# A change to a kernel

A Trainium2 kernel in Tile. Each change is traced through the code before it is run; then its result is given, and at the end why.

## The inputs

From the reference program:

~~~python
D_MODEL = 1024
BATCH = 1
SEQ = 512
DEPTH = 2
CTX_LEN = 256
GRID_W = 64
N_EVEN = (DEPTH + 1) // 2
N_ODD = DEPTH // 2
EPS = 1e-6
M_HEADS = 4
M_HEAD_DIM = D_MODEL // M_HEADS
M_WIDTH = M_HEADS * M_HEAD_DIM
M_CHUNK = 128
M_CONV = 3
P_WINDOWS = (2, 4, 8, 16)
P_GROUPS = len(P_WINDOWS)
P_GROUP_DIM = D_MODEL // P_GROUPS
P_WIDTH = P_GROUPS * P_GROUP_DIM
AB_WIDTH = M_WIDTH + P_WIDTH
N_GATE = 4 * M_HEADS
GATE_OFF = 5 * M_WIDTH + 2 * P_WIDTH
AB_IN = GATE_OFF + N_GATE
A_HEADS = 16
A_KV_HEADS = 4
A_GROUP = A_HEADS // A_KV_HEADS
A_HEAD_DIM = D_MODEL // A_HEADS
A_WIDTH = A_HEADS * A_HEAD_DIM
A_KV_WIDTH = A_KV_HEADS * A_HEAD_DIM
A_WINDOW = 128
A_BLOCK = 128
A_BAND = A_BLOCK + 2 * A_WINDOW
ROPE_BASE = 10000.0
C_IN = 2 * A_WIDTH + 2 * A_KV_WIDTH
kernel_name = 'hybrid_mlstm_pool_swa_diffusion_trunk'
f32 = jnp.float32
_drawn_inputs = setup_inputs
def setup_inputs(seed: int = 0) -> dict:
    key = jax.random.key(seed)
    ks = jax.random.split(key, 20)
    nrm = lambda k, shape, s: jax.random.normal(k, shape, f32) * s
    kg = jax.random.split(ks[9], 2)
    i_bias = nrm(kg[0], (N_EVEN, 2, M_HEADS), 0.1)
    f_bias = jnp.linspace(3.0, 6.0, M_HEADS, dtype=f32) + nrm(kg[1], (N_EVEN, 2, M_HEADS), 0.1)
    return {
        'x': nrm(ks[0], (BATCH, SEQ, D_MODEL), 1.0),
        'c': nrm(ks[1], (BATCH, D_MODEL), 1.0),
        'ctx': nrm(ks[2], (BATCH, CTX_LEN, D_MODEL), 1.0),
        'c_ctx': nrm(ks[3], (D_MODEL,), 1.0),
        'w_mod': nrm(ks[4], (DEPTH, D_MODEL, 3 * D_MODEL), 0.5 * D_MODEL ** -0.5),
        'b_mod': nrm(ks[5], (DEPTH, 3 * D_MODEL), 0.01),
        'g_pre': 1.0 + nrm(ks[6], (DEPTH, D_MODEL), 0.02),
        'g_post': 1.0 + nrm(ks[7], (DEPTH, D_MODEL), 0.02),
        'ab_w_in': nrm(ks[8], (N_EVEN, D_MODEL, AB_IN), D_MODEL ** -0.5),
        'ab_b_gate': jnp.stack([i_bias, f_bias], axis=2).reshape(N_EVEN, N_GATE),
        'ab_conv': nrm(ks[10], (N_EVEN, M_CONV, 2 * M_WIDTH), M_CONV ** -0.5),
        'ab_mnorm': 1.0 + nrm(ks[11], (N_EVEN, M_WIDTH), 0.02),
        'ab_pool_w': nrm(ks[12], (N_EVEN, P_GROUPS, P_GROUP_DIM, P_GROUP_DIM), P_GROUP_DIM ** -0.5),
        'ab_pool_scale': 1.0 + nrm(ks[13], (N_EVEN, P_WIDTH), 0.02),
        'ab_w_out': nrm(ks[14], (N_EVEN, AB_WIDTH, D_MODEL), AB_WIDTH ** -0.5),
        'c_w_in': nrm(ks[15], (N_ODD, D_MODEL, C_IN), D_MODEL ** -0.5),
        'c_sink': nrm(ks[16], (N_ODD, A_HEADS), 1.0),
        'c_w_out': nrm(ks[17], (N_ODD, A_WIDTH, D_MODEL), A_WIDTH ** -0.5),
    }
def setup_inputs(seed=0):
    import zlib
    import numpy as np
    out = dict(_drawn_inputs(seed))
    spreads = {}
    factors = {'g_pre': 3.705, 'g_post': 7.055, 'ab_mnorm': 22.064, 'ab_pool_scale': 8.0, 'c_sink': 64.0}
    for name, (base, spread) in spreads.items():
        noise = np.random.default_rng([zlib.crc32(name.encode()), seed]).standard_normal(out[name].shape)
        drawn = base * np.exp(spread * noise) if base else spread * noise
        out[name] = __import__('jax').numpy.asarray(drawn.astype(out[name].dtype))
    for name, factor in factors.items():
        out[name] = (out[name] * factor).astype(out[name].dtype)
    return out
~~~

## The kernel

This version passes the check below. Parts that the changes do not touch are left out, as marked.

~~~python
from contextlib import ExitStack
import numpy as np
import concourse.bass as bass
import concourse.tile as tile
from concourse import mybir
from concourse.masks import make_identity
from concourse._compat import with_exitstack
F32 = mybir.dt.float32
F32R = mybir.dt.float32r
AF = mybir.ActivationFunctionType
ALU = mybir.AluOpType
AX = mybir.AxisListType
PSUM = bass.MemoryType.PSUM
DRAM = bass.MemoryType.DRAM
P = 128
D = 1024
KT = D // P
NX = 512
NC = 256
T = NX + NC
NT = T // P
H = 4
DH = 256
# ... lines 24 to 80 left out
WSB = 3
GG = (3.0, 1.0, 1.5, 2.0, 2.5)
VK = (8, 8, 8)
HF = 0
C1 = 0
F0 = 2
# ... lines 87 to 103 stand in the diff
KVH = 4
AD = 64
BIG_POS = 60.0
def f32(ap):
    return ap.bitcast(F32)
@with_exitstack
def tile_trunk(ctx: ExitStack, tc: tile.TileContext, x, c, ctx_in, c_ctx, w_mod, b_mod, g_pre, g_post,
# ... lines 111 to 113 left out
    V, S, G, PE, SY = nc.vector, nc.scalar, nc.gpsimd, nc.tensor, nc.sync
# ... lines 115 to 117 left out
    cst = ctx.enter_context(tc.tile_pool(name="cst", bufs=1))
    dram = ctx.enter_context(tc.tile_pool(name="dram", bufs=1, space=DRAM))
# ... lines 120 to 131 left out
    def split(src, hi, lo, hi_eng="a", lo_eng=None):
        if hi_eng == "a":
            S.copy(hi, src)
        elif hi_eng == "g":
            G.tensor_copy(hi, src)
        else:
            V.tensor_copy(hi, src)
        (lo_eng or V).tensor_tensor(lo, src, f32(hi), op=ALU.subtract)
    def ko(ins):
        tc.keep_in_program_order(ins)
    def rstd_from(ssq, n, width, pool, name):
        r = pool.tile([P, width], F32, tag="rs_" + name, name="rs_" + name)
        G.tensor_scalar(r, ssq, 1.0 / n, EPS, op0=ALU.mult, op1=ALU.add)
        r2 = pool.tile([P, width], F32, tag="rr_" + name, name="rr_" + name)
        G.tensor_tensor(r2, r, mhalf[:, 0:width], op=ALU.pow)
        return r2
    cv = cst.tile([P, 144], F32, name="cv")
    cs = cst.tile([P, 2, KT], F32, name="cs")
    A = [cst.tile([P, KT, 2], F32, name=f"A{l}") for l in range(2)]
    Bm = [cst.tile([P, KT, 2], F32, name=f"B{l}") for l in range(2)]
    b1 = [cst.tile([P, KT], F32, name=f"b1_{l}") for l in range(2)]
    mn4 = cst.tile([P, KT], F32, name="mn4")
    ps2 = cst.tile([P, KT], F32, name="ps2")
# ... lines 155 to 165 left out
    WG = 256 + NGATE
    KH = KT // 2
    ggd = [dram.tile([1, D], F32, name=f"ggd{i}") for i in range(3)]
    ysp = [dram.tile([P, T], F32, name=f"ysp{i}") for i in range(8)]
    yp_d = [dram.tile([P, 8, P], F32, name=f"yp{t}") for t in range(NT)]
    part_d = [dram.tile([P, D], F32, name=f"part{t}") for t in range(NT)]
    qk_d = {(n_, h): dram.tile([P, 2, T], F32, name=f"{n_}d{h}") for n_ in "qk" for h in range(H)}
# ... lines 173 to 179 stand in the diff
        return ps0.tile([P, 512], F32, tag=tag, name=nm)
    bias_d = gp.tile([P, NT, 2, H], F32, name="bias_d")
    bias_a = gp.tile([P, NT, 2, H], F32, name="bias_a")
    bias_f = gp.tile([P, NT, 2, H], F32, name="bias_f")
    em = gp.tile([P, NT, 2, H], F32, name="em")
    qv = gp.tile([P, NT, 2, H], F32, name="qv")
    msk = [gp.tile([P, P], F32, name=f"msk{d}") for d in range(2)]
    qdr = dram.tile([NT, 2, H, P], F32, name="qdr")
# ... lines 188 to 195 stand in the diff
    wp = wps.enter_context(tc.tile_pool(name="wp", bufs=6, side="right", reuse_waits="tile"))
    later = []
    def load_p(his, los, i, col0, nm):
        ws = wp.tile([P, 2, 256], F32, tag="ws", name=f"ws_{nm}{i}", bufs=WSB)
        hi = wp.tile([P, 2, WG], F32R, tag="whi", name=f"whi_{nm}{i}")
        lo = wp.tile([P, 2, WG], F32R, tag="wlo", name=f"wlo_{nm}{i}")
# ... lines 202 to 205 left out
    def split_next():
        ws, hi, lo = later.pop(0)
        ko(S.copy(hi, ws))
        ko(V.tensor_tensor(lo, ws, f32(hi), op=ALU.subtract))
# ... lines 210 to 213 left out
    def first_mm(kt, i, tiles=range(NT)):
        hx, ww = ((hhi, 0), (hhi, 1), (hlo, 0))[i]
# ... lines 216 to 220 left out
    with ExitStack() as st0:
        sp = st0.enter_context(tc.tile_pool(name="start", bufs=1, side="right", reuse_waits="tile"))
# ... lines 223 to 301 left out
            ssq = sp.tile([P, 1], F32, tag="ssq", name=f"ssq{t}", bufs=3)
# ... lines 303 to 322 left out
        scale, turned = [], []
# ... lines 324 to 407 left out
    sc_pool = dn.enter_context(tc.tile_pool(name="S", bufs=1, reuse_waits="tile"))
    Sc = [[sc_pool.tile([P, 4, HT], F32R, name=f"S{i}{s_}") for s_ in "hl"] for i in (1, 2, 3)]
    br = dn.enter_context(tc.tile_pool(name="br", bufs=AHEAD, reuse_waits="tile"))
# ... lines 411 to 452 left out
        hi = br.tile([P, 4, 256], F32R, tag="bh", name=f"bh{i}")
        lo = br.tile([P, 4, 256], F32R, tag="bl", name=f"bl{i}")
        S.copy(hi, s_)
        G.tensor_tensor(lo, s_, f32(hi), op=ALU.subtract)
# ... lines 457 to 490 left out
        acc = big(tag, f"v0{gi}").rearrange("p (t c) -> p t c", c=512)
# ... lines 492 to 500 left out
        vs2 = wp.tile([P, 2, DH], F32, tag="ws", name=f"vs0{gi}", bufs=WSB)
# ... lines 502 to 510 left out
            s_make(2)
            produce()
    s_make(3)
# ... lines 514 to 530 stand in the diff
        return evp.tile([P, 2, W_P], F32R, tag="w", name=nm, bufs=3)
    def pool_consts(g):
        SY.dma_start(ivt, inv_cnt[g:g + 1, :].to_broadcast([P, WU]))
# ... lines 534 to 536 left out
    def conv(kind, h, fl):
        ci = (0 if kind == "q" else 8) + 2 * h
        t_ = f32(wide(f"cv_{kind}{h}"))[:, :, 0:WU]
# ... lines 540 to 546 left out
    dd = {}
    def windows(g, up):
# ... lines 549 to 559 left out
        V.tensor_tensor(df, df, ivt.unsqueeze(1).to_broadcast([P, 2, WU]), op=ALU.mult)
# ... lines 561 to 563 left out
        G.tensor_tensor(dl, df, f32(dh), op=ALU.subtract)
        dd[g] = dh, dl
    def silu_flat(g, fl):
# ... lines 567 to 586 stand in the diff
        av = acc[:, 0:768].rearrange("p (t c) -> p t c", c=256)
        if add is not None:
            V.tensor_tensor(t_, av, add[:, 0:768].rearrange("p (t c) -> p t c", c=256), op=ALU.add)
# ... lines 590 to 596 stand in the diff
            g_ = f32(wide(f"rowg_{nm}"))[:, 0, 0:768].rearrange("p (t c) -> p t c", c=256)
            S.activation(g_, av, AF.Tanh, scale=0.5)
            V.scalar_tensor_tensor(t_, g_, 1.0, av, op0=ALU.add, op1=ALU.mult)
# ... lines 600 to 602 left out
    def stream():
        tx, ty = "X", "Y"
        for c_, pair in enumerate(PAIRS):
            (k1, h1), (k2, h2) = pair
            by_row = k1 in "voz"
            X, Y, Z = (None,) * 3
            if k1 == "g":
                pool_consts(h1)
            for p in range(7):
# ... lines 612 to 619 left out
                first, last = p in (0, 1, 3), p in (3, 5, 6)
                ah, al = AOPS[p]
                bh, bl = bops[7 * c_ + p]
# ... lines 623 to 628 stand in the diff
                                             start=(first and j != 1 and k == 0 and i == 0),
                                             stop=(last and k == 3 and i == 2), skip_group_check=True))
                            yield 0.36
# ... lines 632 to 640 left out
                av = acc[:, 0:768].rearrange("p (m c) -> p m c", c=HT) if by_row else col_view(acc)
                if p in (0, 1, 2):
                    kt_ = evp.tile([P, 2, HT], F32, tag=f"p{p}", name=f"p{p}_{c_}")
                    S.copy(kt_, av)
                    if p == 0:
                        p1 = kt_
                    elif p == 1:
# ... lines 648 to 654 stand in the diff
                    fl2 = lambda x_: x_.rearrange("p m c -> p (m c)")
                    if p == 3:
                        row_quad(k1, h1, 0, acc, fl2(p1), f"{c_}a")
# ... lines 658 to 676 left out
                elif p == 6:
                    S.copy(flat[0][:, :, X_A], av[:, :, 0:NX - HT])
                    S.copy(flat[0][:, :, X_B], av[:, :, NX - HT:HT])
                    if k1 == "q":
# ... lines 681 to 687 stand in the diff
    owed = [0.0]
    def run(us):
        owed[0] += us
# ... lines 691 to 699 left out
        G.affine_select(msk[d], msk[d], pattern=[[-1 if d == 0 else 1, P]], compare_op=ALU.is_ge, fill=NEG,
                        base=0, channel_multiplier=1 if d == 0 else -1)
    with ExitStack() as stg:
        gt = stg.enter_context(tc.tile_pool(name="gtmp", bufs=1, side="right", reuse_waits="tile"))
# ... lines 704 to 714 left out
        S.activation(nt_, nt_, AF.Ln, bias=one_c)
# ... lines 716 to 720 left out
        for w, src in enumerate((li, lf)):
# ... lines 722 to 764 left out
        V.tensor_tensor(bias_a, bt, mc, op=ALU.subtract)
        av = bias_a.rearrange("p (c e) d h -> p c e d h", e=2)
# ... lines 767 to 774 left out
        V.tensor_tensor(qv, qv, li, op=ALU.add)
# ... lines 776 to 783 left out
    with ExitStack() as stm:
        mp = stm.enter_context(tc.tile_pool(name="mp", bufs=2, side="right", reuse_waits="tile"))
# ... lines 786 to 833 left out
        side, begun = [], []
# ... lines 835 to 847 left out
    while run(10.0):
        pass
    while mixes:
# ... lines 851 to 894 stand in the diff
                if d == 1 and not odd:
                    segs.append(((t + 1) * P, (t + 2) * P, bias_d))
                if isx:
                    near = (t < 2) if d == 0 else (t >= 2)
                    if near:
                        segs.append((NX, T, bias_a))
                    else:
# ... lines 902 to 912 stand in the diff
            i = 0
            for m in range(2):
                for a_, b_ in ((0, 0), (0, 1), (1, 0)):
                    for a, e_ in (((0, NX), (NX, T)) if isx else ((NX, T),)):
# ... lines 917 to 944 stand in the diff
                turned[h, t] = (at.tile([P, NT, P], F32R, tag="sh", name=f"sh{h}{t}"),
                                at.tile([P, NT, P], F32R, tag="sl", name=f"sl{h}{t}"))
# ... lines 947 to 1083 stand in the diff
        for i in parts:
            ws = wp.tile([P, 2, 256], F32, tag="ws", name=f"ws_{nm}{i}", bufs=WS1)
            pl, sfx = (wp, "") if pool is None else (pool, f"{nm}{i}")
            hi = pl.tile([P, 2, 256], F32R, tag="whi" + sfx, name=f"whi_{nm}{i}")
            lo = pl.tile([P, 2, 256], F32R, tag="wlo" + sfx, name=f"wlo_{nm}{i}")
# ... lines 1089 to 1095 left out
    h1p = r1.enter_context(tc.tile_pool(name="h1p", bufs=1, reuse_waits="tile"))
    h1h = [h1p.tile([P, KT, P], F32R, name=f"h1h{t}") for t in range(4)]
    h1l = [h1p.tile([P, KT, P], F32R, name=f"h1l{t}") for t in range(4)]
    wp = r1.enter_context(tc.tile_pool(name="wp1", bufs=WR1, reuse_waits="tile"))
    r1c = ctx.enter_context(ExitStack())
    wkv = r1c.enter_context(tc.tile_pool(name="wkv", bufs=1, reuse_waits="tile"))
    h1cp = r1c.enter_context(tc.tile_pool(name="h1cp", bufs=1, reuse_waits="tile"))
# ... lines 1103 to 1105 left out
    fc = fcs.enter_context(tc.tile_pool(name="fc", bufs=1, reuse_waits="tile"))
    gg = [fc.tile([P, D], F32, name=f"gg{i}") for i in range(2)]
    fx = fcs.enter_context(tc.tile_pool(name="fx", bufs=2, reuse_waits="tile"))
# ... lines 1109 to 1113 left out
        ssq = fx.tile([P, 1], F32, tag="ssq", name=f"ssqo{t}")
        S.activation(junk, acc, AF.Square, accum_out=ssq)
        r = rstd_from(ssq, D, 1, fx, "f")
        V.scalar_tensor_tensor(junk, acc, r, gg[w_], op0=ALU.mult, op1=ALU.mult)
        V.tensor_tensor(xr, junk, xr, op=ALU.add)
# ... lines 1119 to 1121 left out
        ssq = fx.tile([P, 1], F32, tag="ssq", name=f"sq{t}")
        S.activation(jk, xr, AF.Square, accum_out=ssq)
# ... lines 1124 to 1146 left out
    with ExitStack() as sto:
        op_ = sto.enter_context(tc.tile_pool(name="op", bufs=2, side="right", reuse_waits="tile"))
        po = sto.enter_context(tc.tile_pool(name="po", bufs=3, space=PSUM, reuse_waits="tile"))
        src, fin = {}, {}
        for gi, tiles in enumerate(((0, 1, 2), (3, 4, 5))):
            ny = len(tiles) * P
            accs = [po.tile([P, D], F32, tag="po", name=f"po{t}") for t in tiles]
# ... lines 1154 to 1156 left out
                    ws = op_.tile([P, D], F32, tag="ows", name=f"ows{gi}{k}", bufs=2)
                    SY.dma_start(ws, w_out[0, k * P:(k + 1) * P, :])
                    ys = op_.tile([P, 384], F32, tag="oys", name=f"oys{gi}{k}")
                    SY.dma_start(ys[:, 0:ny], ysp[k][:, c0:c0 + ny])
                    whi = op_.tile([P, D], F32R, tag="owh", name=f"owh{gi}{k}")
                    wlo = op_.tile([P, D], F32R, tag="owl", name=f"owl{gi}{k}")
                    yhi = op_.tile([P, 384], F32R, tag="oyh", name=f"oyh{gi}{k}")
# ... lines 1164 to 1191 left out
    with ExitStack() as sta:
        ap = sta.enter_context(tc.tile_pool(name="ap", bufs=2, side="right", reuse_waits="tile"))
        psM = sta.enter_context(tc.tile_pool(name="psM", bufs=1, space=PSUM, reuse_waits="tile"))
        psf = sta.enter_context(ExitStack())
        psF = psf.enter_context(tc.tile_pool(name="psF", bufs=1, space=PSUM, reuse_waits="tile"))
# ... lines 1197 to 1204 left out
        def open_rope():
            nonlocal apr, cosb, sinb
            stk = sta.enter_context(ExitStack())
            apr = stk.enter_context(tc.tile_pool(name="apr", bufs=2, side="right", reuse_waits="tile"))
# ... lines 1209 to 1245 left out
            tp = psM.tile([P, 512], F32, tag="tp", name=f"trk{t}", bufs=2)
# ... lines 1247 to 1261 left out
                ws = stage.tile([P, 512], F32, tag="ws", name=f"wos{k}{j}", bufs=sb)
# ... lines 1263 to 1288 left out
        psS = sta.enter_context(tc.tile_pool(name="psS", bufs=2, space=PSUM, reuse_waits="tile"))
        psE = sta.enter_context(tc.tile_pool(name="psE", bufs=1, space=PSUM, reuse_waits="tile"))
        r1c.close()
        aprs.close()
        woe = sta.enter_context(tc.tile_pool(name="woe", bufs=1, side="right", reuse_waits="tile"))
        for k in range(NE):
            load_wo(k, woe, wp, NE, WS1)
        apq = sta.enter_context(tc.tile_pool(name="apq", bufs=2, side="right", reuse_waits="tile"))
        ogp = sta.enter_context(tc.tile_pool(name="ogp", bufs=1, side="right", reuse_waits="tile"))
        og = [ogp.tile([P, KT, P], F32, name=f"og{i}") for i in range(4)]
        ap2 = sta.enter_context(tc.tile_pool(name="ap2", bufs=2, side="right", reuse_waits="tile"))
# ... lines 1300 to 1310 left out
            def __init__(self, g, i):
                self.g, self.i, self.nm = g, i, f"{g}{i}"
                self.keys = key_tiles(i)
                self.n = len(self.keys) * P
                self.mx = ap2.tile([P, 4], F32, tag="mx", name="mx" + self.nm)
                self.den = ap2.tile([P, 4], F32, tag="dn", name="dn" + self.nm)
                self.ps, self.hl, self.pv = [], [], None
# ... lines 1318 to 1329 left out
                pS = psS.tile([P, 512], F32, tag="S", name="S" + nm)
# ... lines 1331 to 1342 left out
                    es = ap2.tile([P, 4], F32, tag="es", name="es" + self.nm)
# ... lines 1344 to 1347 left out
            def turn(self, j):
                tp = psM.tile([P, 512], F32, tag="tp", name=f"pt{self.nm}{j}", bufs=2)
                for hh in range(4):
                    ko(PE.transpose(tp[:, hh * P:(hh + 1) * P], self.ps[hh][:, j * P:(j + 1) * P], ident))
                ph_ = ap2.tile([P, 512], F32R, tag="ph", name=f"ph{self.nm}{j}", bufs=LAG + 1)
                pl_ = ap2.tile([P, 512], F32R, tag="pl", name=f"pl{self.nm}{j}", bufs=LAG + 1)
                split(tp, ph_, pl_)
                self.hl.append((ph_, pl_))
            def values(self, j):
                if j == 0:
                    self.pv = psM.tile([P, 512], F32, tag="pv", name="pv" + self.nm)
                for pi, pp_ in enumerate(self.hl[j]):
                    ko(PE.matmul(self.pv, vS[:, self.keys[j], self.g, :], pp_, start=(j == 0 and pi == 0),
                                 stop=(j == len(self.keys) - 1 and pi == 1)))
# ... lines 1362 to 1365 left out
                tg = psM.tile([P, 512], F32, tag="tp", name="tg" + self.nm, bufs=2)
# ... lines 1367 to 1371 left out
            def close(self):
                g, pvv = self.g, self.pv.rearrange("p (j e q) -> p j e q", e=2, q=P)
                ot = ap2.tile([P, 2, P], F32, tag="ot", name="ot" + self.nm)
                S.copy(ot[0:64], pvv[64:128, :, 0, :])
                S.copy(ot[64:128], pvv[0:64, :, 1, :])
                V.tensor_tensor(ot[0:64], pvv[0:64, :, 0, :], ot[0:64], op=ALU.add)
                V.tensor_tensor(ot[64:128], pvv[64:128, :, 1, :], ot[64:128], op=ALU.add)
                (G if g < OGG else V).tensor_tensor(og[self.i][:, 2 * g:2 * g + 2, :], self.gt, ot, op=ALU.mult)
# ... lines 1380 to 1390 left out
                tp = psM.tile([P, 512], F32, tag="tp", name=f"trq{g}{t0}", bufs=2)
# ... lines 1392 to 1411 left out
                        zts[g] = apq.tile([P, 4, 256], F32, tag="zt", name=f"zt{g}")
                hi, lo = loaded[c_]
                acc = psM.tile([P, 512], F32, tag="acc", name=f"acc1{kind}{g}{t0}", bufs=2).rearrange("p (t c) -> p t c", c=256)
# ... lines 1415 to 1454 left out
                acc = psM.tile([P, 512], F32, tag="acc", name=f"fin{i}{b}{n}", bufs=2)[:, 0:w]
# ... lines 1456 to 1484 left out
        def pump():
            while len(prepped) < len(parts):
                p = parts[len(prepped)]
                if p not in ready or len(prepped) - sum(("o",) + q in done for q in parts) >= 2:
                    break
                out_prep(*p)
                prepped.append(p)
# ... lines 1492 to 1522 left out
        waiting = []
        atts = [(int(a[0]), int(a[1])) for a in ORD.split()]
        prev = None
        fill, credit = None, 0.0
        need(("q", 0, 0))
        for _ in range(PRE):
# ... lines 1529 to 1574 left out
        for _ in fill:
# ... lines 1576 to 1623 left out
~~~

## The check

Each version is built for the chip and then run in the instruction-level simulator with its race detector on. The run must end, and the outputs must be finite and agree with the reference within bounds. A version can fail by a data race, a semaphore race, a deadlock, NaN or inf, wrong values, a read of memory that it has not written, or a refusal by the build. The simulator fills memory that was never written with NaN and refuses most reads of bytes that still belong to an earlier tile. Tile gives a tile its slot at its first write; tiles of one tag take their slots in the order in which the code first writes them, while other ready work may be reordered; a deadlock over slots is found when the kernel is built. The race detector takes semaphore waits and drains, with what follows from them, as order. Queue order serves between TensorE's matmuls and transposes, except in the row-tile case below; on another engine it does not order a compute instruction's write after an earlier compute instruction's read, whatever the distance. It also counts as data races, when nothing orders them, two engines on one PSUM bank and 32-partition quadrant, reads included; two matmuls from different row tiles of one tiling mode into one bank and quadrant; and two Pool instructions in which different Q7 cores both read or both write the same 16 partitions, the cores being counted from each operand's start partition. A wait on an engine's compute instruction covers its earlier compute instructions. Most reads of SBUF or PSUM bytes last written under another tensor's name are refused, padding included.

## Change 1, to the kernel above

~~~diff
--- before.py
+++ after.py
@@ -87,17 +87,23 @@
 YS = 1.2
 SIDE = 4
 WINDOWS = (2, 4, 8, 16)
-PAIRS = ((('q', 0), ('k', 0)), (('g', 3), ('u', 3)), (('q', 1), ('k', 1)), (('o', 0), ('z', 0)),
+PAIRS = ((('q', 0), ('k', 0)), (('g', 3), ('u', 3)), (('o', 0), ('z', 0)), (('q', 1), ('k', 1)),
          (('g', 2), ('u', 2)), (('o', 1), ('z', 1)), (('q', 2), ('k', 2)), (('g', 1), ('u', 1)),
-         (('v', 2), ('v', 3)), (('q', 3), ('k', 3)), (('o', 2), ('z', 2)), (('g', 0), ('u', 0)),
-         (('o', 3), ('z', 3)))
+         (('o', 2), ('z', 2)), (('q', 3), ('k', 3)), (('g', 0), ('u', 0)), (('o', 3), ('z', 3)),
+         (('v', 2), ('v', 3)))
 HT = 384
 AHEAD = 5
 EB = 3
-GRUN = (4.0, 3.0, 4.0, 4.0)
+GRUN = (8.0, 4.0, 4.0, 4.0)
 SIDE_US = 2.6
 WB = 3
-FILL = (1.0, 0.8, 0.6, 6.0)
+FILL = (0.5, 1.4, 1.4, 1.4, 9.0, 0.0)
+FSTART = 1
+YTB = 1
+OTB = 5
+EBB = 4
+LAGT = 2
+W0S = 3
 PAD = 8
 GRID_W = 64
 AH = 16
@@ -173,7 +179,8 @@
     row_d = {(n_, h): dram.tile([P, NT, DH], F32, name=f"{n_}d{h}") for n_ in "voz" for h in range(H)}
     l0 = ctx.enter_context(ExitStack())
     gp = l0.enter_context(tc.tile_pool(name="gates", bufs=1, reuse_waits="tile"))
-    ps0 = l0.enter_context(tc.tile_pool(name="ps0", bufs=1, space=PSUM, reuse_waits="tile"))
+    pss = l0.enter_context(ExitStack())
+    ps0 = pss.enter_context(tc.tile_pool(name="ps0", bufs=1, space=PSUM, reuse_waits="tile"))
     def big(tag, nm):
         return ps0.tile([P, 1024], F32, tag=tag, name=nm)
     def bank(tag, nm):
@@ -188,8 +195,10 @@
     dn = ctx.enter_context(ExitStack())
     rr = dn.enter_context(tc.tile_pool(name="rr", bufs=6, reuse_waits="tile"))
     hp_pool = dn.enter_context(tc.tile_pool(name="hT", bufs=1, reuse_waits="tile"))
-    hhi = [hp_pool.tile([P, T], F32R, name=f"hhi{k}") for k in range(KT)]
-    hlo = [hp_pool.tile([P, T], F32R, name=f"hlo{k}") for k in range(KT)]
+    hhi, hlo = [], []
+    for k in range(KT):
+        hhi.append(hp_pool.tile([P, T], F32R, name=f"hhi{k}"))
+        hlo.append(hp_pool.tile([P, T], F32R, name=f"hlo{k}"))
     wps = ctx.enter_context(ExitStack())
     rawp = wps.enter_context(tc.tile_pool(name="rawp", bufs=1, side="right", reuse_waits="tile"))
     raw = [rawp.tile([P, 4, T], F32, name=f"raw{b}") for b in range(2)]
@@ -514,17 +523,18 @@
     produce()
     wps.close()
     ev = ctx.enter_context(ExitStack())
+    eva = ev.enter_context(tc.tile_pool(name="eva", bufs=1, side="right", reuse_waits="tile"))
     evp = ev.enter_context(tc.tile_pool(name="ev", bufs=1, side="right", reuse_waits="tile"))
     W_P = PAD + NX + PAD + NC + PAD
     WU = NX + PAD + NC
     flat = []
     for i in range(2):
-        fl = evp.tile([P, 2, W_P], F32, name=f"flat{i}")
+        fl = eva.tile([P, 2, W_P], F32, name=f"flat{i}")
         G.memset(fl, 0.0)
         flat.append(fl)
-    ivt = evp.tile([P, WU], F32, name="ivt")
-    pwh = evp.tile([P, 2, DH], F32R, name="pwh")
-    pwl = evp.tile([P, 2, DH], F32R, name="pwl")
+    ivt = eva.tile([P, WU], F32, name="ivt")
+    pwh = eva.tile([P, 2, DH], F32R, name="pwh")
+    pwl = eva.tile([P, 2, DH], F32R, name="pwl")
     X_A, X_B = slice(PAD + HT, PAD + NX), slice(2 * PAD + NX, 2 * PAD + T)
     F_A = slice(PAD, PAD + HT)
     def wide(nm):
@@ -567,20 +577,20 @@
         th_ = f32(wide(f"zg{g}"))[:, :, 0:WU]
         S.activation(th_, fl[:, :, PAD:PAD + WU], AF.Tanh, scale=0.5)
         V.scalar_tensor_tensor(fl[:, :, PAD:PAD + WU], th_, 1.0, fl[:, :, PAD:PAD + WU], op0=ALU.add, op1=ALU.mult)
-    def mix(g, zg):
-        yt = f32(wide(f"ytp{g}"))
-        for m in range(2):
-            for (a, e_, o_), tag in (((0, NX, 0), "hp"), ((NX, T, PAD), "tp")):
-                acc = bank(tag, f"mix{g}{m}{a}")
-                for k in range(2):
-                    for i, (ww, dx) in enumerate(((pwh, 0), (pwh, 1), (pwl, 0))):
-                        ko(PE.matmul(acc[:, 0:e_ - a], ww[:, k, m * P:(m + 1) * P], dd[g][dx][:, k, a + o_:e_ + o_],
-                                     start=(k == 0 and i == 0), stop=(k == 1 and i == 2)))
-                ci = 2 * g + m
-                V.scalar_tensor_tensor(yt[:, m, a:e_], acc[:, 0:e_ - a], ps2[:, ci:ci + 1],
-                                       zg[:, m, PAD + a + o_:PAD + e_ + o_], op0=ALU.mult, op1=ALU.mult)
-        for t in range(NT):
-            SY.dma_start(yp_d[t][:, 2 * g:2 * g + 2, :], yt[:, :, t * P:(t + 1) * P])
+    def mix(g, zg, m):
+        for (a, e_, o_), tag in (((0, NX, 0), "hp"), ((NX, T, PAD), "tp")):
+            acc = bank(tag, f"mix{g}{m}{a}")
+            for k in range(2):
+                for i, (ww, dx) in enumerate(((pwh, 0), (pwh, 1), (pwl, 0))):
+                    ko(PE.matmul(acc[:, 0:e_ - a], ww[:, k, m * P:(m + 1) * P], dd[g][dx][:, k, a + o_:e_ + o_],
+                                 start=(k == 0 and i == 0), stop=(k == 1 and i == 2)))
+            ci = 2 * g + m
+            zs = zg[:, m, PAD + a + o_:PAD + e_ + o_]
+            V.scalar_tensor_tensor(zs, acc[:, 0:e_ - a], ps2[:, ci:ci + 1], zs, op0=ALU.mult, op1=ALU.mult)
+        if m:
+            for t in range(NT):
+                o_ = PAD + t * P + (PAD if t >= 4 else 0)
+                SY.dma_start(yp_d[t][:, 2 * g:2 * g + 2, :], zg[:, :, o_:o_ + P])
     mixes = []
     def row_quad(kind, h, half, acc, add, nm):
         t_ = f32(wide(f"row_{nm}"))[:, 0, 0:768].rearrange("p (t c) -> p t c", c=256)
@@ -590,7 +600,7 @@
             av = t_
         if kind == "v":
             if add is None:
-                S.copy(t_, av)
+                V.tensor_copy(t_, av)
         elif kind == "o":
             S.activation(t_, av, AF.Tanh, scale=0.5)
         else:
@@ -623,6 +633,8 @@
                 if by_row:
                     for j in range(3):
                         ts_ = slice(j * P, (j + 1) * P)
+                        if j == 1 and p == 4 and mixes:
+                            mixes.pop(0)()
                         for k in range(4):
                             for i, (xx, ww) in enumerate(((ah, bh), (ah, bl), (al, bh))):
                                 ko(PE.matmul(acc[:, j * 256:j * 256 + 256], xx[k][:, ts_], ww[:, k, :],
@@ -648,7 +660,7 @@
                         p5 = kt_
                     else:
                         u2 = kt_
-                if p == 3 and mixes:
+                if p == 4 and mixes:
                     mixes.pop(0)()
                 produce()
                 if by_row:
@@ -681,7 +693,7 @@
                         conv(k1, h1, flat[0])
                     else:
                         silu_flat(h1, flat[0])
-                        mixes.append(lambda g=h1: mix(g, flat[0]))
+                        mixes.extend([lambda g=h1, m=m: mix(g, flat[0], m) for m in range(2)])
                 yield 0.0
             tx, ty = ty, tx
     dense = stream()
@@ -851,44 +863,80 @@
         mixes.pop(0)()
     ev.close()
     dn.close()
+    pss.close()
     with ExitStack() as sth:
+        hd0 = sth.enter_context(tc.tile_pool(name="heads0", bufs=1, side="right", reuse_waits="tile"))
         hd = sth.enter_context(tc.tile_pool(name="heads", bufs=1, side="right", reuse_waits="tile"))
+        at0 = sth.enter_context(tc.tile_pool(name="attn0", bufs=1, reuse_waits="tile"))
         at = sth.enter_context(tc.tile_pool(name="attn", bufs=2, reuse_waits="tile"))
+        at2 = sth.enter_context(tc.tile_pool(name="attn2", bufs=1, reuse_waits="tile"))
         wo0 = sth.enter_context(tc.tile_pool(name="wo0", bufs=1, reuse_waits="tile"))
         ssqh = gp.tile([P, NT], F32, name="ssqh")
         qk, vt, qbs, ots, hss = {}, {}, {}, {}, {}
-        def load_head(h):
+        tasks, first = [], []
+        ps0 = sth.enter_context(tc.tile_pool(name="ps1", bufs=1, space=PSUM, reuse_waits="tile"))
+        class Pinned:
+            def __init__(self, e):
+                self.e = e
+            def __getattr__(self, n_):
+                return lambda *a_, **k_: ko(getattr(self.e, n_)(*a_, **k_))
+        V2, S2 = Pinned(V), Pinned(S)
+        def split2(src, hi, lo, lo_eng=None):
+            S2.copy(hi, src)
+            (lo_eng or V2).tensor_tensor(lo, src, f32(hi), op=ALU.subtract)
+        def load_head(h, at_step):
             s2 = h % 2
-            for n_ in "qk":
-                st_ = at.tile([P, 2, T], F32, tag="st", name=f"st_{n_}{h}")
+            def part(n_):
+                st_ = at0.tile([P, 2, T], F32, tag="st", name=f"st_{n_}{h}", bufs=2)
                 SY.dma_start(st_, qk_d[n_, h])
-                hi = hd.tile([P, 2, T], F32R, tag=f"{n_}h{s2}", name=f"{n_}h{h}")
-                lo = hd.tile([P, 2, T], F32R, tag=f"{n_}l{s2}", name=f"{n_}l{h}")
-                for m in range(2):
-                    split(st_[:, m, :], hi[:, m, :], lo[:, m, :], lo_eng=G)
+                hi = (hd if s2 else hd0).tile([P, 2, T], F32R, tag=f"{n_}h{s2}", name=f"{n_}h{h}")
+                lo = (hd if s2 else hd0 if n_ == "q" else at0).tile([P, 2, T], F32R, tag=f"{n_}l{s2}", name=f"{n_}l{h}")
                 qk[n_, h] = hi, lo
-            qb = at.tile([P, 2, T], F32, tag="qb", name=f"qb{h}", bufs=2)
+                def rnd(m):
+                    split2(st_[:, m, :], hi[:, m, :], lo[:, m, :], lo_eng=G)
+                return rnd
+            def values_part():
+                st_ = at0.tile([P, NT, DH], F32, tag="st", name=f"st_v{h}", bufs=2)
+                SY.dma_start(st_, row_d["v", h])
+                vt[h] = [hd.tile([P, NT, DH], F32R, tag=f"v{s_}{s2}", name=f"v{s_}{h}") for s_ in "hl"]
+                def rnd(t):
+                    split2(st_[:, t:t + 2, :], *(x_[:, t:t + 2, :] for x_ in vt[h]), lo_eng=G)
+                return [lambda t=t: rnd(t) for t in (4, 0, 2)]
+            rq, rk = part("q"), part("k")
+            qb = (hd if s2 else at0).tile([P, 2, T], F32, tag=f"qb{s2}", name=f"qb{h}", bufs=1)
             for d in range(2):
                 SY.dma_start(qb[:, d, :].rearrange("p (t s) -> p t s", s=P),
                              qdr[:, d, h, :].unsqueeze(0).to_broadcast([P, NT, P]))
             qbs[h] = qb
-            st_ = at.tile([P, NT, DH], F32, tag="st", name=f"st_v{h}")
-            SY.dma_start(st_, row_d["v", h])
-            vt[h] = [hd.tile([P, NT, DH], F32R, tag=f"v{s_}{s2}", name=f"v{s_}{h}") for s_ in "hl"]
-            split(st_, *vt[h], lo_eng=G)
+            if at_step < 0:
+                for m in range(2):
+                    rq(m)
+                    rk(m)
+                return values_part
+            for m in range(2):
+                tasks.append((at_step + 1, lambda m=m: rq(m)))
+                tasks.append((at_step + 1, lambda m=m: rk(m)))
+            tasks.append((at_step + 1, lambda: tasks.extend((now[0] + 1, f_) for f_ in values_part())))
         es, rows, turned = {}, {}, {}
         def decays(h, t):
             isx = t < 4
             qb = qbs[h]
             ts_ = slice(t * P, (t + 1) * P)
             ef = at.tile([P, T], F32, tag="ef", name=f"ef{h}{t}", bufs=EB)
-            eb = at.tile([P, T], F32, tag="eb", name=f"eb{h}{t}", bufs=EB)
+            eb = at.tile([P, T], F32, tag="eb", name=f"eb{h}{t}", bufs=EBB)
             es[h, t] = ef, eb
             col = lambda tl, d: tl[:, t, d, h:h + 1]
             odd = t % 2
             for d, e in ((0, ef), (1, eb)):
-                V.scalar_tensor_tensor(e[:, ts_], qb[:, d, ts_], col(bias_d, d), msk[d], op0=ALU.add, op1=ALU.min)
-                S.activation(e[:, ts_], e[:, ts_], AF.Exp)
+                V2.scalar_tensor_tensor(e[:, ts_], qb[:, d, ts_], col(bias_d, d), msk[d], op0=ALU.add, op1=ALU.min)
+        def decays2(h, t):
+            isx = t < 4
+            qb = qbs[h]
+            ts_ = slice(t * P, (t + 1) * P)
+            ef, eb = es[h, t]
+            col = lambda tl, d: tl[:, t, d, h:h + 1]
+            odd = t % 2
+            for d, e in ((0, ef), (1, eb)):
                 segs = []
                 if d == 0 and odd:
                     segs.append(((t - 1) * P, t * P, bias_d))
@@ -902,11 +950,10 @@
                         segs.append((0, 2 * P, bias_a) if d == 0 else (2 * P, NX, bias_a))
                         segs.append((NX, T, bias_f))
                 for a, e_, bt_ in segs:
-                    S.activation(e[:, a:e_], qb[:, d, a:e_], AF.Exp, bias=col(bt_, d))
+                    S2.activation(e[:, a:e_], qb[:, d, a:e_], AF.Exp, bias=col(bt_, d))
+                S2.activation(e[:, ts_], e[:, ts_], AF.Exp)
         def scores(h, t, tag):
             isx = t < 4
-            s0 = 0 if isx else NX
-            ef, eb = es[h, t]
             pq = big(tag, f"pq{h}{t}")
             den = at.tile([P, 4], F32, tag="den", name=f"den{h}{t}")
             ts_ = slice(t * P, (t + 1) * P)
@@ -917,28 +964,34 @@
                         ko(PE.matmul(pq[:, a:e_], qk["q", h][a_][:, m, ts_], qk["k", h][b_][:, m, a:e_],
                                      start=(i == 0), stop=(i == 5)))
                     i += 1
+            return pq, den
+        def weigh(h, t, pq, den):
+            isx = t < 4
+            s0 = 0 if isx else NX
+            ef, eb = es[h, t]
+            ts_ = slice(t * P, (t + 1) * P)
             if isx:
-                V.scalar_tensor_tensor(ef[:, 0:(t + 1) * P], pq[:, 0:(t + 1) * P], 1.0, ef[:, 0:(t + 1) * P],
-                                       op0=ALU.mult, op1=ALU.mult, accum_out=den[:, 0:1])
-                V.scalar_tensor_tensor(ef[:, NX:T], pq[:, NX:T], 1.0, ef[:, NX:T],
-                                       op0=ALU.mult, op1=ALU.mult, accum_out=den[:, 2:3])
-                V.tensor_tensor(den[:, 0:1], den[:, 0:1], den[:, 2:3], op=ALU.add)
+                V2.scalar_tensor_tensor(ef[:, 0:(t + 1) * P], pq[:, 0:(t + 1) * P], 1.0, ef[:, 0:(t + 1) * P],
+                                        op0=ALU.mult, op1=ALU.mult, accum_out=den[:, 0:1])
+                V2.scalar_tensor_tensor(ef[:, NX:T], pq[:, NX:T], 1.0, ef[:, NX:T],
+                                        op0=ALU.mult, op1=ALU.mult, accum_out=den[:, 2:3])
+                V2.tensor_tensor(den[:, 0:1], den[:, 0:1], den[:, 2:3], op=ALU.add)
             else:
-                V.scalar_tensor_tensor(ef[:, NX:(t + 1) * P], pq[:, NX:(t + 1) * P], 1.0, ef[:, NX:(t + 1) * P],
-                                       op0=ALU.mult, op1=ALU.mult, accum_out=den[:, 0:1])
-            V.scalar_tensor_tensor(eb[:, t * P:T], pq[:, t * P:T], 1.0, eb[:, t * P:T],
-                                   op0=ALU.mult, op1=ALU.mult, accum_out=den[:, 1:2])
+                V2.scalar_tensor_tensor(ef[:, NX:(t + 1) * P], pq[:, NX:(t + 1) * P], 1.0, ef[:, NX:(t + 1) * P],
+                                        op0=ALU.mult, op1=ALU.mult, accum_out=den[:, 0:1])
+            V2.scalar_tensor_tensor(eb[:, t * P:T], pq[:, t * P:T], 1.0, eb[:, t * P:T],
+                                    op0=ALU.mult, op1=ALU.mult, accum_out=den[:, 1:2])
             rd = at.tile([P, 2], F32, tag="rd", name=f"rd{h}{t}")
-            V.scalar_tensor_tensor(rd, den[:, 0:2], -1.0, den[:, 0:2], op0=ALU.mult, op1=ALU.max)
-            V.tensor_tensor(rd, rd, em[:, t, :, h], op=ALU.max)
-            V.reciprocal(rd, rd)
-            S.activation(eb[:, t * P:T], eb[:, t * P:T], AF.Copy, scale=rd[:, 1:2])
+            V2.scalar_tensor_tensor(rd, den[:, 0:2], -1.0, den[:, 0:2], op0=ALU.mult, op1=ALU.max)
+            V2.tensor_tensor(rd, rd, em[:, t, :, h], op=ALU.max)
+            V2.reciprocal(rd, rd)
+            V2.tensor_scalar(eb[:, t * P:T], eb[:, t * P:T], rd[:, 1:2], None, op0=ALU.mult)
             if t * P > s0:
-                V.tensor_scalar(eb[:, s0:t * P], ef[:, s0:t * P], rd[:, 0:1], None, op0=ALU.mult)
-            V.scalar_tensor_tensor(eb[:, ts_], ef[:, ts_], rd[:, 0:1], eb[:, ts_], op0=ALU.mult, op1=ALU.add)
+                V2.tensor_scalar(eb[:, s0:t * P], ef[:, s0:t * P], rd[:, 0:1], None, op0=ALU.mult)
+            V2.scalar_tensor_tensor(eb[:, ts_], ef[:, ts_], rd[:, 0:1], eb[:, ts_], op0=ALU.mult, op1=ALU.add)
             if isx:
-                V.scalar_tensor_tensor(eb[:, NX:T], ef[:, NX:T], rd[:, 0:1], eb[:, NX:T],
-                                       op0=ALU.mult, op1=ALU.add)
+                V2.scalar_tensor_tensor(eb[:, NX:T], ef[:, NX:T], rd[:, 0:1], eb[:, NX:T],
+                                        op0=ALU.mult, op1=ALU.add)
             rows[h, t] = eb
         def turn(h, t, part):
             if (h, t) not in turned:
@@ -947,137 +1000,194 @@
             sh, sl = turned[h, t]
             g = ((0, 1, 2), (3, 4, 5))[part] if t < 4 else (4, 5)
             n = len(g)
-            tp = bank("tp", f"stp{h}{t}{g[0]}")
+            tp = bank(("tp", "hp")[part], f"stp{h}{t}{g[0]}")
             for j, s in enumerate(g):
                 ko(PE.transpose(tp[:, j * P:(j + 1) * P], rows[h, t][:, s * P:(s + 1) * P], ident))
             tv = tp[:, 0:n * P].rearrange("p (s q) -> p s q", q=P)
-            split(tv, sh[:, g[0]:g[0] + n, :], sl[:, g[0]:g[0] + n, :])
+            split2(tv, sh[:, g[0]:g[0] + n, :], sl[:, g[0]:g[0] + n, :])
         def values(h, t):
             sh, sl = turned[h, t]
             vh, vl = vt[h]
             if h not in hss:
                 hss[h] = at.tile([P, NT, DH], F32, tag="hs", name=f"hs{h}")
+            hs, to = hss[h], ots[h, t]
             stl = (0, 1, 2, 3, 4, 5) if t < 4 else (4, 5)
-            ph = bank("hp", f"ph{h}{t}")
+            ph = bank("ph", f"ph{h}{t}")
             for j, s in enumerate(stl):
                 for i, (ss, vv) in enumerate(((sh, vh), (sh, vl), (sl, vh))):
                     ko(PE.matmul(ph[:, 0:DH], ss[:, s, :], vv[:, s, :], start=(j == 0 and i == 0),
                                  stop=(j == len(stl) - 1 and i == 2)))
-            S.copy(hss[h][:, t, :], ph[:, 0:DH])
-        def load_oz(h):
-            for n_ in "oz":
-                ots[n_, h] = at.tile([P, NT, DH], F32, tag=f"{n_}t", name=f"{n_}t{h}", bufs=1)
-                SY.dma_start(ots[n_, h], row_d[n_, h])
+            V2.scalar_tensor_tensor(hs[:, t, :], to, 1.0, ph[:, 0:DH], op0=ALU.add, op1=ALU.mult)
+            return lambda: S2.activation(to, hs[:, t, :], AF.Square, accum_out=ssqh[:, t:t + 1])
+        def load_o(h, t):
+            ots[h, t] = at2.tile([P, DH], F32, tag="ot", name=f"ot{h}{t}", bufs=OTB)
+            SY.dma_start(ots[h, t], row_d["o", h][:, t, :])
+        def load_z(h):
+            ots["z", h] = at2.tile([P, NT, DH], F32, tag="zt", name=f"zt{h}", bufs=1)
+            SY.dma_start(ots["z", h], row_d["z", h])
         def norm_head(h):
-            to, zz, hs = ots["o", h], ots["z", h], hss[h]
-            ssq = ssqh
-            V.scalar_tensor_tensor(hs, to, 1.0, hs, op0=ALU.add, op1=ALU.mult)
-            for t in range(NT):
-                S.activation(to[:, t, :], hs[:, t, :], AF.Square, accum_out=ssq[:, t:t + 1])
-            r2 = rstd_from(ssq, 4 * DH, NT, gp, "hd")
-            G.tensor_tensor(hs, hs, zz, op=ALU.mult)
-            for t in range(NT):
-                V.tensor_scalar(hs[:, t, :], hs[:, t, :], r2[:, t:t + 1], None, op0=ALU.mult)
+            zz, hs = ots["z", h], hss[h]
+            r2 = rstd_from(ssqh, 4 * DH, NT, gp, "hd")
+            def rest(t):
+                V2.scalar_tensor_tensor(hs[:, t, :], hs[:, t, :], r2[:, t:t + 1], zz[:, t, :],
+                                        op0=ALU.mult, op1=ALU.mult)
+            return [lambda t=t: rest(t) for t in range(NT)]
         yts = {}
         def turn_y(h, m, g0, g1):
             hs, ci = hss[h], 2 * h + m
             if (h, m) not in yts:
-                yts[h, m] = at.tile([P, T], F32, tag="yt", name=f"yt{h}{m}")
+                yts[h, m] = at2.tile([P, T], F32, tag="yt", name=f"yt{h}{m}", bufs=YTB)
             yt = yts[h, m]
-            tp = bank("tp", f"ytp{h}{m}{g0}")
+            tp = bank("hp" if g0 else "tp", f"ytp{h}{m}{g0}")
             for t in range(g0, g1):
                 ko(PE.transpose(tp[:, (t - g0) * P:(t - g0 + 1) * P], hs[:, t, m * P:(m + 1) * P], ident))
-            S.activation(yt[:, g0 * P:g1 * P], tp[:, 0:(g1 - g0) * P], AF.Copy, scale=mn4[:, ci:ci + 1])
+            S2.activation(yt[:, g0 * P:g1 * P], tp[:, 0:(g1 - g0) * P], AF.Copy, scale=mn4[:, ci:ci + 1])
             if g1 == NT:
                 SY.dma_start(ysp[ci], yt)
         wres, ytl = {}, {}
+        now = [-1]
         def load_w0(n, k):
-            ws = wo0.tile([P, 512], F32, tag="ws", name=f"w0s{n}{k}", bufs=2)
+            ws = wo0.tile([P, 512], F32, tag="ws", name=f"w0s{n}{k}", bufs=W0S)
             SY.dma_start(ws, w_out[0, (8 + k) * P:(9 + k) * P, n * 512:n * 512 + 512])
-            hi = wo0.tile([P, 512], F32R, tag="wh", name=f"w0h{n}{k}", bufs=8)
-            lo = wo0.tile([P, 512], F32R, tag="wl", name=f"w0l{n}{k}", bufs=8)
-            split(ws, hi, lo, lo_eng=G)
-            wres[n, k] = hi, lo
+            def rnd():
+                hi = wo0.tile([P, 512], F32R, tag="wh", name=f"w0h{n}{k}", bufs=8)
+                lo = wo0.tile([P, 512], F32R, tag="wl", name=f"w0l{n}{k}", bufs=8)
+                split2(ws, hi, lo, lo_eng=G if n else V2)
+                wres[n, k] = hi, lo
+            return rnd
         def load_y(n, t):
-            ys = wo0.tile([P, 8, P], F32, tag="ys", name=f"y0s{n}{t}")
+            ys = wo0.tile([P, 8, P], F32, tag="ys", name=f"y0s{n}{t}", bufs=1)
             SY.dma_start(ys, yp_d[t])
-            hi = wo0.tile([P, 8, P], F32R, tag="yh", name=f"y0h{n}{t}", bufs=2)
-            lo = wo0.tile([P, 8, P], F32R, tag="yl", name=f"y0l{n}{t}", bufs=2)
-            split(ys, hi, lo, lo_eng=G)
-            ytl[n, t] = hi, lo
+            def rnd(b):
+                if b == 0:
+                    ytl[n, t] = [wo0.tile([P, 8, P], F32R, tag="y" + s_, name=f"y0{s_}{n}{t}", bufs=2) for s_ in "hl"]
+                sl = slice(4 * b, 4 * b + 4)
+                split2(ys[:, sl, :], *(x_[:, sl, :] for x_ in ytl[n, t]), lo_eng=G if n or t else V2)
+                ytl[n, t, b] = True
+            return [lambda b=b: rnd(b) for b in range(2)]
+        seq = [(n, t) for n in range(2) for t in range(NT)]
         def fill_units():
-            seq = [(n, t) for n in range(2) for t in range(NT)]
-            load_y(0, 0)
-            for k in range(8):
-                load_w0(0, k)
-            acc = None
             for u, (n, t) in enumerate(seq):
-                if t % 2 == 0:
-                    acc = big("Y", f"f{n}{t}")
+                dst = bank("fa", f"f{n}{t}")
                 if u + 1 < len(seq):
-                    load_y(*seq[u + 1])
-                hi, lo = ytl[n, t]
-                dst = acc[:, (t % 2) * 512:(t % 2) * 512 + 512]
+                    first.extend((now[0] + 1, f_) for f_ in load_y(*seq[u + 1]))
                 for k in range(8):
+                    while (n, t, k // 4) not in ytl or (n, k) not in wres:
+                        yield None
+                    hi, lo = ytl[n, t]
                     wh, wl = wres[n, k]
                     for i, (yy, ww) in enumerate(((hi, wh), (hi, wl), (lo, wh))):
                         ko(PE.matmul(dst, yy[:, k, :], ww, start=(k == 0 and i == 0), stop=(k == 7 and i == 2)))
                     if n == 0 and t == NT - 1:
-                        load_w0(1, k)
+                        tasks.append((now[0] + 1, load_w0(1, k)))
                     yield 0.69
-                if t % 2:
-                    po_ = wo0.tile([P, 2, 512], F32, tag="po_", name=f"po_{n}{t}")
-                    S.copy(po_, acc.rearrange("p (t c) -> p t c", c=512))
-                    for j in range(2):
-                        SY.dma_start(part_d[t - 1 + j][:, n * 512:n * 512 + 512], po_[:, j, :])
+                po_ = wo0.tile([P, 512], F32, tag="po", name=f"po_{n}{t}", bufs=2)
+                S2.copy(po_, dst)
+                SY.dma_start(part_d[t][:, n * 512:n * 512 + 512], po_)
+                yield None
         filler = fill_units()
         owed[0] = 0.0
         def fill(us):
             owed[0] += us
             while owed[0] > 0:
-                d = next(filler, None)
-                if d is None:
+                d = next(filler, 0)
+                if not d:
                     owed[0] = 0.0
-                    return False
+                    return d is None
                 owed[0] -= d
             return True
         items = [(h, t) for h in range(H) for t in (4, 5, 0, 1, 2, 3)]
         NI = len(items)
-        load_head(0)
-        decays(*items[0])
-        decays(*items[1])
-        ends = []
-        for n in range(NI + 2):
+        v0_rnd = load_head(0, -1)
+        for i_ in range(2):
+            decays(*items[i_])
+            decays2(*items[i_])
+        for f_ in load_y(0, 0):
+            f_()
+        w0_rnd = [load_w0(0, k) for k in range(W0S)]
+        def w0_next(m):
+            for k in range(m, m + 4):
+                w0_rnd[k]()
+                if k + W0S < 8:
+                    w0_rnd.append(load_w0(0, k + W0S))
+        v0_rnd = v0_rnd()
+        w0_next(0)
+        ends, square = [], None
+        def pump(n):
+            while n > 0:
+                for todo in (first, tasks):
+                    i_ = next((i for i, e in enumerate(todo) if e[0] <= now[0]), None)
+                    if i_ is not None:
+                        break
+                else:
+                    break
+                todo.pop(i_)[1]()
+                n -= 1
+        for n in range(NI + LAGT + 1):
+            now[0] = n
+            ctx_step = n < NI and items[n][1] >= 4
+            fb, fa = FILL[2:4] if ctx_step else FILL[0:2]
+            mine = [e[1] for e in ends if e[0] <= n]
+            ends = [e for e in ends if e[0] > n]
+            tn, vn = n - LAGT, n - LAGT - 1
+            if 0 <= tn < NI:
+                turn(*items[tn], 0)
+            if square:
+                square()
+                square = None
+            pump(1)
             if n < NI:
                 h, t = items[n]
-                if n % 6 == 1 and h + 1 < H:
-                    load_head(h + 1)
-                if n % 6 == 2:
-                    load_oz(h)
-                scores(h, t, "XZ"[n % 2])
-            fill(FILL[0])
-            if 1 <= n <= NI:
-                turn(*items[n - 1], 0)
+                if n % 6 == 2 and h + 1 < H:
+                    load_head(h + 1, n)
+                load_o(h, t)
+                if n % 6 == 5:
+                    load_z(h)
+                got = scores(h, t, "XZ"[n % 2])
+            else:
+                fill(fa)
+            if 0 <= tn < NI and items[tn][1] < 4:
+                turn(*items[tn], 1)
             if n + 2 < NI:
                 decays(*items[n + 2])
-            if ends:
-                turn_y(*ends.pop(0))
-            if 2 <= n:
-                values(*items[n - 2])
-                if (n - 2) % 6 == 5:
-                    h_ = (n - 2) // 6
-                    norm_head(h_)
-                    ends += [(h_, m, g0, g1) for m in range(2) for g0, g1 in ((0, 4), (4, 6))]
-            fill(FILL[1])
-            if 1 <= n <= NI and items[n - 1][1] < 4:
-                turn(*items[n - 1], 1)
-            fill(FILL[2])
-        fill(FILL[3])
-        while ends:
-            turn_y(*ends.pop(0))
+            if n < NI:
+                weigh(h, t, *got)
+            if n == 0:
+                w0_next(4)
+                for f_ in v0_rnd:
+                    f_()
+            pump(1)
+            if n + 2 < NI:
+                decays2(*items[n + 2])
+            if not 0 <= vn:
+                fill(fa)
+            else:
+                fill(fb)
+                square = values(*items[vn])
+                if mine:
+                    turn_y(*mine.pop(0))
+                fill(fa)
+                if vn % 6 == 5:
+                    square()
+                    square = None
+                    h_ = vn // 6
+                    rest = norm_head(h_)
+                    if n >= NI:
+                        fill(2.0)
+                        for f_ in rest:
+                            f_()
+                    else:
+                        tasks[0:0] = [(n + 1, f_) for f_ in rest]
+                    ends += [(n + 3 + i_, (h_, m, g0, g1))
+                             for i_, (m, g0, g1) in enumerate(((0, 0, 4), (0, 4, 6), (1, 0, 4), (1, 4, 6)))]
+            pump(3)
+        fill(FILL[4])
+        for e in ends:
+            turn_y(*e[1])
             fill(0.7)
-        while fill(10.0):
-            pass
+        now[0] += 5
+        while tasks or first or fill(10.0):
+            pump(99)
     l0.close()
     def load_q(src, col0, nm, pool=None, lo_eng=None, his=None, los=None, parts=range(4)):
         his, los = [] if his is None else his, [] if los is None else los
~~~

### Trace

1. The hunks, in order.
 - Constants: `PAIRS` is reordered and `GRUN` and `FILL` change. New are `FSTART=1`, `OTB=5`, `EBB=4`, `LAGT=2`, `W0S=3`, `YTB=1`.
 - `ps0` moves to its own stack `pss`. `hhi` and `hlo` tiles are made alternately.
 - `flat`, `ivt`, `pwh`, `pwl` move to pool `eva`.
 - `mix` takes one `m` and writes into `zg`. The v copy goes to V. The pops of `mixes` move to p=4.
 - The head phase gets PSUM pool `ps1`, `Pinned` engines, task queues `first` and `tasks`, split decays, scores/weigh, a lag of two, per-tile `ot`, and a one-bank filler.

2. Can `mix` lose its operands? `dd[g]` holds two `w` slots of three until both halves have run.
 - Each g pair is followed by an o/z pair: 3 by 0, 2 by 1, 1 by 2, 0 by 3.
 - That pair pops one half before j=1 of p=4 and the other after p=4, before any p=4 row work.
 - The p=3 `row_quad` for o needs one `w` tile, and `mix` no longer takes one, so one slot is enough.
 - Both halves precede the next q pair's write of `flat[0]` and the next `pool_consts`.

3. Are the in-place indices of `mix` right? X uses PAD..PAD+512 and ctx uses 2·PAD+512..2·PAD+768. The DMA offset adds PAD at t≥4, giving 8+512+8 for t=4. These agree. Pads stay untouched. The VectorE op reads PSUM once and SBUF once. Its matmuls use `hp` and `tp`, not the bank of the open row accumulator, so a `start` there clears no bits of `acc` (the Trainium skill's PSUM page: the zero region is one bank).

4. PSUM in the head phase: X and Z take 2 banks each; `tp`, `hp`, `ph`, `fa` take 1 each. That is 8. `ps0` is rebound in the function scope that `big` and `bank` close over, so they use the new pool, and `pss` has closed first.

5. Slot lives by step n.
 - `ef`, 3 slots: `decays(n+2)` leaves n, n+1, n+2 live, since `weigh(n-1)` is past.
 - `eb`, 4 slots: both parts of `turn(n-2)` come before `decays(n+2)`, leaving n-1..n+2.
 - `sh`/`sl`, 2 slots: `turn(n-2)` meets only `values(n-3)`.
 - `ot`, 5 slots: item n-4 is squared before `load_o(n)`, so 4 are live.
 - `hs`, 2 slots: head 0 finishes at n=8 and its `turn_y` calls run at 11..14; head 2 first writes at n=15.
 - `yt`, 1 slot: the DMA of m=0 is coded at 12, the first write of m=1 at 13.

6. Could scores read q/k tiles that are not rounded yet? `load_head(h+1)` runs at n=6h+2 and four roundings are due from n+1. Five pops occur per step.
 - Worst case is head 3, loaded at n=14. The six `rest` tasks of head 1 go in front.
 - n=15 takes five rests. n=16 takes the last rest and rq, rk, rq, rk. Scores need them at n=18.
 - `values_part` runs at n=17, after two `first` tasks. Its old tenant, head 1's v, was last read at n=14. The v roundings run at n=18 and 19, and values need them at n=21. Closed.

7. Are the rests done before `turn_y` and `load_z`? For head 1 they end at n=16; `turn_y` starts at 17, and `load_z` into the single `zt` is at 17 too. The last `square` is forced before `norm_head`; the others ran one step after their values, before the rests. Each step has at most one due end, so `mine.pop(0)` drops none.

8. Filler by hand, 0.69 per k, with `None` resetting `owed`. n=0: k0-2; n=1: to 5; n=2: to 7; n=3: the eighth, then `None`. Unit 1 runs at n=4..6, unit 2 at 7..9, and so on three steps each, so unit 5 is at 16..18.
 - During it `load_w0(1,k)` starts its DMAs. The loads of k0-2 fill the three `ws` slots at n=16, and k3 is loaded at n=17 before the rounding of k0 in the code.
 - Does that close a cycle? The k3 DMA waits for readers of k0's `ws`. Those need the k0 DMA, earlier pinned ScalarE work, and a `wh` slot whose old reader is unit 5's k0 matmul. None needs the k3 DMA, and other ready work may pass it. No cycle.
 - Weights 0-5 are rounded by the end of n=18, and unit 6 stops at five k in n=19, where 6 and 7 follow. A missing one would only yield `None`.

9. Can the tail loop for ever? `first` entries are stamped `now+1`, and `now` is raised only once, to 31, so a unit starting after that with a successor to load would leave `first` full.
 - Unit 7 runs at n=22..24, unit 8 at 24..26, unit 9 starts at n=26 and has six k's after `fill(2.0)`.
 - `fill(9.0)` ends unit 9. The first `fill(0.7)` starts unit 10 with `now=26`, so y11 is stamped 27. It yields `None` as y10 is unrounded.
 - At 31 `pump(99)` rounds y10 and y11 into two slots; the old tenants, y8 and y9, are finished. Units 10 and 11 run, and `fill` then gets 0 and returns False. The loop ends.
 - The y11 DMA into the single `ys` precedes y10's readers in code, but those do not depend on it. Same shape as step 8, no cycle.

10. SBUF bytes per partition in the head phase.
 - New: `at0` 24576, `hd0` 18432, `hd` 55296, `at` 46080 plus small, `at2` 14336, `wo0` 63488, in all 222208.
 - Old: `at` 86016, `hd` 73728, `wo0` 61440, in all 221184. Growth is 1024.
 - Against 229376 bytes active, 7168 remain. Printed `gates` and constants take about 3 KiB. The rest of `cst` is left out, so the sum cannot be finished. The old form leaves 8192, so any limit between is narrow but not shown broken.

11. Operands: `values` reads `to` in SBUF and `ph` in PSUM, one PSUM input. GpSimd roundings touch only SBUF. `tp` read by ScalarE and then VectorE is ordered through `hi`. Score regions never written for t≥4 are not read, as weigh starts at NX.

12. `GRUN[0]=8` runs more of the stream inside the gate stage, whose `bank` use is left out. v2/v3 last is harmless: the stream drains before any `load_head`.

13. Weighing: the riskiest new thing is deferred work queues against single slots and fixed time stamps. The hand count closes it, with unit 10 starting at `now=26`. Remaining doubt lies in the tight space and the hidden gate lines. The forecast is a pass.

Verdict before the run: it passes the check (chance of passing: 77 in 100).

### Result

The version passed the check. It also gave the right result on a Trainium2 chip.

## Why change 1 passed

A near version deadlocked:

~~~text
DeadlockException: Deadlock detected!
Tile y0s15_7489 (needed by I-7490, InstDMACopy from kernel.py::1060) is waiting for a slot of tag 'ys' of pool 'wo0' (bufs=1); all of that tag's slots are held by y0s14_7416.
Tile owh02_7692 (needed by I-7698, InstTensorCopy from kernel.py::140) is waiting for a slot of tag 'owh' of pool 'op' (bufs=2); all of that tag's slots are held by owh00_7632, owh01_7662.
Tile oyh02_7694 (needed by I-7696, InstTensorCopy from kernel.py::140) is waiting for a slot of tag 'oyh' of pool 'op' (bufs=2); all of that tag's slots are held by oyh00_7634, oyh01_7664.
[cut]
~~~

From that version to this one:

~~~diff
--- before.py
+++ after.py
@@ -874,5 +874,5 @@
         ssqh = gp.tile([P, NT], F32, name="ssqh")
         qk, vt, qbs, ots, hss = {}, {}, {}, {}, {}
-        tasks = []
+        tasks, first = [], []
         ps0 = sth.enter_context(tc.tile_pool(name="ps1", bufs=1, space=PSUM, reuse_waits="tile"))
         class Pinned:
@@ -913,5 +913,5 @@
                     rq(m)
                     rk(m)
-                return values_part()
+                return values_part
             for m in range(2):
                 tasks.append((at_step + 1, lambda m=m: rq(m)))
@@ -1071,5 +1071,5 @@
                 dst = bank("fa", f"f{n}{t}")
                 if u + 1 < len(seq):
-                    tasks[0:0] = [(now[0] + 1, f_) for f_ in load_y(*seq[u + 1])]
+                    first.extend((now[0] + 1, f_) for f_ in load_y(*seq[u + 1]))
                 for k in range(8):
                     while (n, t, k // 4) not in ytl or (n, k) not in wres:
@@ -1111,12 +1111,16 @@
                 if k + W0S < 8:
                     w0_rnd.append(load_w0(0, k + W0S))
+        v0_rnd = v0_rnd()
         w0_next(0)
         ends, square = [], None
         def pump(n):
             while n > 0:
-                i_ = next((i for i, e in enumerate(tasks) if e[0] <= now[0]), None)
-                if i_ is None:
+                for todo in (first, tasks):
+                    i_ = next((i for i, e in enumerate(todo) if e[0] <= now[0]), None)
+                    if i_ is not None:
+                        break
+                else:
                     break
-                tasks.pop(i_)[1]()
+                todo.pop(i_)[1]()
                 n -= 1
         for n in range(NI + LAGT + 1):
@@ -1183,8 +1187,6 @@
             fill(0.7)
         now[0] += 5
-        while tasks or fill(10.0):
-            for _, f_ in tasks:
-                f_()
-            tasks = []
+        while tasks or first or fill(10.0):
+            pump(99)
     l0.close()
     def load_q(src, col0, nm, pool=None, lo_eng=None, his=None, los=None, parts=range(4)):
~~~

The place most easily broken is the single `ys` slot. `ys = wo0.tile(..., tag="ys", ..., bufs=1)` is refilled by the next `load_y`, while the roundings that empty it sit in a queue. Unit (1,3) starts at n=26, so the roundings of `y0s14` are stamped 27. Before `now[0] += 5`, the first `fill(0.7)` starts unit (1,4), which loads `y0s15`.

Here `first.extend(...)` appends, and `pump` takes the first due entry of `first`. So both halves of `y0s14` are rounded ahead of those of `y0s15`, and the slot comes free.

The near version used `tasks[0:0] = [...]`, and its tail ran `for _, f_ in tasks`. That coded the roundings of `y0s15` ahead of those of `y0s14`. `split2` issues its copy through `S2`, a `Pinned` engine, whose `ko` fixes program order; for n=1 the subtraction goes to plain `G`. The copy of `y0s15` waits for its DMA, the DMA for the slot, and the slot for copies pinned behind it. The message names that DMA and "all of that tag's slots are held by y0s14_7416". The pinned copies closing the cycle are likely, as it does not name them. The `owh` and `oyh` waits are likely downstream.

The rule comes from the code (`keep_in_program_order`, `bufs=1`) and from the check's text on slots.

The trace in hindsight. The forecast was right. Step 9 decided it: it found the exact moment, unit 10 started with y10 unrounded, and its counts recompute (six k's of unit 9 after `fill(2.0)`, stamps 27, `now` 31). Its reason for no cycle was thin: it never says that `first` is served oldest first, which is what separates this version from the deadlocked one at this slot (the printed diff also moves the call of head 0's `values_part`). Step 10 rested on the left-out part of `cst`. It measured against 229376 bytes, where the Trainium skill's SBUF page gives about 208 KiB usable; the counted 222208 bytes were nevertheless accepted by the build. Step 12 rested on left-out gate lines. The result settles both for this build and run.

To carry over. Where deferred roundings empty a one-slot staging tile and are pinned in program order, check that the queue serves an older tile's roundings before a newer tile's, above all in the drain after the main loop, where time stamps stand still.
